# Filler matmuls on the TensorEngine during the routing phase, between output projection and the first expert's gather

A Trainium2 kernel in raw Bass, reviewed for correctness before it was run.

## The reference

~~~python
import numpy as np
import jax, jax.numpy as jnp
from jax import lax
D_MODEL = 1024
BATCH = 1
SEQ = 256
DEPTH = 1
DEC_BATCH = 8
DEC_SEQ = 8
PAST_LEN = 2048
PAGE_SIZE = 128
MIX_WIDTH = D_MODEL
RET_WIDTH = MIX_WIDTH // 2
RET_HEADS = 4
RET_HEAD_DIM = RET_WIDTH // RET_HEADS
MLSTM_WIDTH = MIX_WIDTH - RET_WIDTH
MLSTM_HEADS = 4
MLSTM_HEAD_DIM = MLSTM_WIDTH // MLSTM_HEADS
CONV_WIDTH = 4
CHUNK = 128
ROPE_BASE = 10000.0
N_EXPERTS = 32
TOP_K = 4
D_FF = D_MODEL
SWIGLU_LIMIT = 7.0
SWIGLU_ALPHA = 1.702
EXPERT_BLOCK = 128
N_MOD = 6
EPS = 1e-6
PROJ_SIZES = (RET_WIDTH, RET_WIDTH, RET_WIDTH, RET_WIDTH, 2 * MLSTM_WIDTH, MLSTM_WIDTH, MLSTM_WIDTH, MLSTM_HEADS, MLSTM_HEADS)
PROJ_COLS = sum(PROJ_SIZES)
kernel_name = 'hybrid_retention_mlstm_moe_step'
def rms_norm(x, g):
    xf = x.astype(jnp.float32)
    y = xf * lax.rsqrt(jnp.mean(xf * xf, axis=-1, keepdims=True) + EPS)
    return (y * g.astype(jnp.float32)).astype(x.dtype)
def head_norm(x, g):
    mu = jnp.mean(x, axis=-1, keepdims=True)
    xc = x - mu
    var = jnp.mean(xc * xc, axis=-1, keepdims=True)
    return xc * lax.rsqrt(var + EPS) * g.astype(jnp.float32)
def rotary(x, pos):
    half = x.shape[-1] // 2
    inv_freq = jnp.power(ROPE_BASE, -jnp.arange(half, dtype=jnp.float32) / half)
    ang = pos.astype(jnp.float32)[:, None] * inv_freq[None, :]
    cos = jnp.cos(ang)[None, :, None, :]
    sin = jnp.sin(ang)[None, :, None, :]
    x1, x2 = x[..., :half], x[..., half:]
    return jnp.concatenate([x1 * cos - x2 * sin, x2 * cos + x1 * sin], axis=-1)
def to_chunks(x, L):
    B, T, H = x.shape[:3]
    x = x.reshape((B, T // L, L, H) + x.shape[3:])
    return jnp.moveaxis(x, (1, 2), (0, 3))
def from_chunks(x):
    x = jnp.moveaxis(x, (0, 3), (1, 2))
    B, NC, L, H = x.shape[:4]
    return x.reshape((B, NC * L, H) + x.shape[4:])
def retention(q, k, v, S0, log_gamma):
    T = q.shape[1]
    L = min(CHUNK, T)
    idx = jnp.arange(L, dtype=jnp.float32)
    rel = idx[:, None] - idx[None, :]
    decay = jnp.where(rel >= 0, jnp.exp(log_gamma[:, None, None] * jnp.maximum(rel, 0.0)), 0.0)
    q_decay = jnp.exp(log_gamma[:, None] * (idx + 1.0))[..., None]
    k_decay = jnp.exp(log_gamma[:, None] * (L - 1.0 - idx))[..., None]
    chunk_decay = jnp.exp(log_gamma * L)[:, None, None]
    def step(S, inp):
        qc, kc, vc = inp
        scores = jnp.einsum('bhid,bhjd->bhij', qc, kc) * decay
        out = jnp.einsum('bhij,bhje->bhie', scores, vc) + jnp.einsum('bhid,bhde->bhie', qc * q_decay, S)
        S = chunk_decay * S + jnp.einsum('bhjd,bhje->bhde', kc * k_decay, vc)
        return S, out
    S, out = lax.scan(step, S0, (to_chunks(q, L), to_chunks(k, L), to_chunks(v, L)))
    return S, from_chunks(out)
def mlstm(q, k, v, i_pre, log_f, C0, n0, m0):
    T = q.shape[1]
    L = min(CHUNK, T)
    causal = jnp.tril(jnp.ones((L, L), dtype=bool))
    def step(carry, inp):
        C, n, m = carry
        qc, kc, vc, ic, fc = inp
        b = jnp.cumsum(fc, axis=-1)
        d_log = jnp.where(causal, b[..., :, None] - b[..., None, :] + ic[..., None, :], -jnp.inf)
        inter_log = b + m[..., None]
        m_t = jnp.maximum(inter_log, jnp.max(d_log, axis=-1))
        w_intra = jnp.exp(d_log - m_t[..., None])
        w_inter = jnp.exp(inter_log - m_t)
        s = jnp.einsum('bhid,bhjd->bhij', qc, kc) * w_intra
        num = jnp.einsum('bhij,bhje->bhie', s, vc) + w_inter[..., None] * jnp.einsum('bhid,bhde->bhie', qc, C)
        den = jnp.sum(s, axis=-1) + w_inter * jnp.einsum('bhid,bhd->bhi', qc, n)
        h = num / jnp.maximum(jnp.abs(den), jnp.exp(-m_t))[..., None]
        b_last = b[..., -1]
        w_log = b_last[..., None] - b + ic
        m_new = jnp.maximum(b_last + m, jnp.max(w_log, axis=-1))
        w_k = jnp.exp(w_log - m_new[..., None])[..., None] * kc
        carry_decay = jnp.exp(b_last + m - m_new)
        C = carry_decay[..., None, None] * C + jnp.einsum('bhjd,bhje->bhde', w_k, vc)
        n = carry_decay[..., None] * n + jnp.sum(w_k, axis=2)
        return (C, n, m_new), h
    inputs = (to_chunks(q, L), to_chunks(k, L), to_chunks(v, L), to_chunks(i_pre, L), to_chunks(log_f, L))
    (C, n, m), h = lax.scan(step, (C0, n0, m0), inputs)
    return C, n, m, from_chunks(h)
def causal_conv(x, buf, w, b):
    T = x.shape[1]
    xp = jnp.concatenate([buf.astype(x.dtype), x], axis=1)
    y = b
    for j in range(CONV_WIDTH):
        y = y + w[j] * xp[:, j:j + T]
    return jax.nn.silu(y), xp[:, xp.shape[1] - (CONV_WIDTH - 1):]
def moe(x, w_router, b_router, w_up, b_up, w_down, b_down):
    T, D = x.shape
    logits = (x @ w_router + b_router).astype(jnp.float32)
    top_vals, top_idx = lax.top_k(logits, TOP_K)
    gates = jax.nn.softmax(top_vals, axis=-1)
    flat_e = top_idx.reshape(-1)
    order = jnp.argsort(flat_e)
    sorted_e = flat_e[order]
    tok = order // TOP_K
    counts = jnp.bincount(flat_e, length=N_EXPERTS)
    padded = (counts + EXPERT_BLOCK - 1) // EXPERT_BLOCK * EXPERT_BLOCK
    pad_end = jnp.cumsum(padded)
    pad_start = pad_end - padded
    start = jnp.cumsum(counts) - counts
    dest = pad_start[sorted_e] + (jnp.arange(T * TOP_K) - start[sorted_e])
    n_blocks = -(-(T * TOP_K) // EXPERT_BLOCK) + N_EXPERTS
    cap = n_blocks * EXPERT_BLOCK
    slot_tok = jnp.full((cap,), T, dtype=jnp.int32).at[dest].set(tok.astype(jnp.int32))
    block_e = jnp.minimum(jnp.searchsorted(pad_end, jnp.arange(n_blocks) * EXPERT_BLOCK, side='right'), N_EXPERTS - 1)
    x_pad = jnp.concatenate([x, jnp.zeros((1, D), x.dtype)], axis=0)
    xb = x_pad[slot_tok].reshape(n_blocks, EXPERT_BLOCK, D)
    def expert(args):
        xe, e = args
        hu = xe @ w_up[e] + b_up[e]
        gate = jnp.minimum(hu[:, :D_FF], SWIGLU_LIMIT)
        lin = jnp.clip(hu[:, D_FF:], -SWIGLU_LIMIT, SWIGLU_LIMIT)
        glu = gate * jax.nn.sigmoid(SWIGLU_ALPHA * gate)
        return ((lin + 1.0) * glu) @ w_down[e] + b_down[e]
    yb = lax.map(expert, (xb, block_e))
    y_sorted = yb.reshape(cap, D)[dest]
    weights = gates.reshape(-1)[order]
    out = jax.ops.segment_sum(y_sorted.astype(jnp.float32) * weights[:, None], tok, num_segments=T)
    return out.astype(x.dtype)
def layer(x, pos, c, S_ret, C, n, m, conv_buf, w_mod, b_mod, g_mix, g_ffn, w_in, b_igate, b_fgate, w_conv, b_conv, g_ret, g_mlstm, w_out, w_router, b_router, w_up, b_up, w_down, b_down):
    B, T, D = x.shape
    f32 = jnp.float32
    mod = (jax.nn.silu(c) @ w_mod + b_mod)[:, None, :]
    sh_a, sc_a, gt_a, sh_f, sc_f, gt_f = jnp.split(mod, N_MOD, axis=-1)
    h = rms_norm(x, g_mix) * (1.0 + sc_a) + sh_a
    p = h @ w_in
    cuts = [int(s) for s in np.cumsum(PROJ_SIZES)[:-1]]
    rq, rk, rv, rg, mqk, mv, mo, mi, mf = jnp.split(p, cuts, axis=-1)
    def heads(t, H):
        return t.astype(f32).reshape(B, T, H, -1)
    log_gamma = jnp.log1p(-jnp.exp2(-5.0 - jnp.arange(RET_HEADS, dtype=f32)))
    q_r = rotary(heads(rq, RET_HEADS), pos)
    k_r = rotary(heads(rk, RET_HEADS), pos) * RET_HEAD_DIM ** -0.5
    S_new, y_r = retention(q_r, k_r, heads(rv, RET_HEADS), S_ret.astype(f32), log_gamma)
    y_r = jax.nn.silu(rg.astype(f32)) * head_norm(y_r, g_ret).reshape(B, T, RET_WIDTH)
    qk, conv_new = causal_conv(mqk, conv_buf, w_conv, b_conv)
    mq, mk = jnp.split(qk, 2, axis=-1)
    i_pre = mi.astype(f32) + b_igate.astype(f32)
    log_f = jax.nn.log_sigmoid(mf.astype(f32) + b_fgate.astype(f32))
    C_new, n_new, m_new, y_m = mlstm(heads(mq, MLSTM_HEADS), heads(mk, MLSTM_HEADS) * MLSTM_HEAD_DIM ** -0.5, heads(mv, MLSTM_HEADS), i_pre, log_f, C.astype(f32), n.astype(f32), m.astype(f32))
    y_m = jax.nn.sigmoid(mo.astype(f32)) * head_norm(y_m, g_mlstm).reshape(B, T, MLSTM_WIDTH)
    mixed = jnp.concatenate([y_r, y_m], axis=-1).astype(x.dtype) @ w_out
    x = x + gt_a * mixed
    h2 = rms_norm(x, g_ffn) * (1.0 + sc_f) + sh_f
    x = x + gt_f * moe(h2.reshape(B * T, D), w_router, b_router, w_up, b_up, w_down, b_down).reshape(B, T, D)
    return x, S_new, C_new, n_new, m_new, conv_new
def setup_inputs(seed: int = 0) -> dict:
    key = jax.random.key(seed)
    ks = iter(jax.random.split(key, 32))
    f32 = jnp.float32
    def nrm(shape, scale):
        return jax.random.normal(next(ks), shape, f32) * scale
    return {
        'x_prompt': nrm((BATCH, SEQ, D_MODEL), 1.0),
        'x_sample': nrm((DEC_BATCH, DEC_SEQ, D_MODEL), 1.0),
        'c_prompt': nrm((BATCH, D_MODEL), 1.0),
        'c_sample': nrm((DEC_BATCH, D_MODEL), 1.0),
        'state_ret': nrm((DEPTH, DEC_BATCH, RET_HEADS, RET_HEAD_DIM, RET_HEAD_DIM), 0.5),
        'state_mlstm_c': nrm((DEPTH, DEC_BATCH, MLSTM_HEADS, MLSTM_HEAD_DIM, MLSTM_HEAD_DIM), 0.5),
        'state_mlstm_n': nrm((DEPTH, DEC_BATCH, MLSTM_HEADS, MLSTM_HEAD_DIM), 0.5),
        'state_mlstm_m': nrm((DEPTH, DEC_BATCH, MLSTM_HEADS), 1.0),
        'state_conv': nrm((DEPTH, DEC_BATCH, CONV_WIDTH - 1, 2 * MLSTM_WIDTH), 1.0),
        'w_mod': nrm((DEPTH, D_MODEL, N_MOD * D_MODEL), 0.5 * D_MODEL ** -0.5),
        'b_mod': nrm((DEPTH, N_MOD * D_MODEL), 0.02),
        'g_mix': 1.0 + nrm((DEPTH, D_MODEL), 0.02),
        'g_ffn': 1.0 + nrm((DEPTH, D_MODEL), 0.02),
        'w_in': nrm((DEPTH, D_MODEL, PROJ_COLS), D_MODEL ** -0.5),
        'b_igate': nrm((DEPTH, MLSTM_HEADS), 0.1),
        'b_fgate': jnp.linspace(3.0, 6.0, MLSTM_HEADS, dtype=f32)[None, :] + nrm((DEPTH, MLSTM_HEADS), 0.1),
        'w_conv': nrm((DEPTH, CONV_WIDTH, 2 * MLSTM_WIDTH), CONV_WIDTH ** -0.5),
        'b_conv': nrm((DEPTH, 2 * MLSTM_WIDTH), 0.02),
        'g_ret': 1.0 + nrm((DEPTH, RET_HEADS, RET_HEAD_DIM), 0.02),
        'g_mlstm': 1.0 + nrm((DEPTH, MLSTM_HEADS, MLSTM_HEAD_DIM), 0.02),
        'w_out': nrm((DEPTH, MIX_WIDTH, D_MODEL), MIX_WIDTH ** -0.5),
        'w_router': nrm((DEPTH, D_MODEL, N_EXPERTS), D_MODEL ** -0.5),
        'b_router': nrm((DEPTH, N_EXPERTS), 0.01),
        'w_up': nrm((DEPTH, N_EXPERTS, D_MODEL, 2 * D_FF), D_MODEL ** -0.5),
        'b_up': nrm((DEPTH, N_EXPERTS, 2 * D_FF), 0.02),
        'w_down': nrm((DEPTH, N_EXPERTS, D_FF, D_MODEL), D_FF ** -0.5),
        'b_down': nrm((DEPTH, N_EXPERTS, D_MODEL), 0.02),
        'g_final': 1.0 + nrm((D_MODEL,), 0.02),
    }
def reference(x_prompt, x_sample, c_prompt, c_sample, state_ret, state_mlstm_c, state_mlstm_n, state_mlstm_m, state_conv, w_mod, b_mod, g_mix, g_ffn, w_in, b_igate, b_fgate, w_conv, b_conv, g_ret, g_mlstm, w_out, w_router, b_router, w_up, b_up, w_down, b_down, g_final):
    f32 = jnp.float32
    bp, tp = x_prompt.shape[0], x_prompt.shape[1]
    ts = x_sample.shape[1]
    pos_p = jnp.arange(tp, dtype=jnp.int32)
    pos_s = PAST_LEN + jnp.arange(ts, dtype=jnp.int32)
    zero_ret = jnp.zeros((bp, RET_HEADS, RET_HEAD_DIM, RET_HEAD_DIM), f32)
    zero_c = jnp.zeros((bp, MLSTM_HEADS, MLSTM_HEAD_DIM, MLSTM_HEAD_DIM), f32)
    zero_n = jnp.zeros((bp, MLSTM_HEADS, MLSTM_HEAD_DIM), f32)
    zero_m = jnp.zeros((bp, MLSTM_HEADS), f32)
    zero_conv = jnp.zeros((bp, CONV_WIDTH - 1, 2 * MLSTM_WIDTH), x_prompt.dtype)
    xp, xs = x_prompt, x_sample
    new_p, new_s = [], []
    for l in range(DEPTH):
        lp = (w_mod[l], b_mod[l], g_mix[l], g_ffn[l], w_in[l], b_igate[l], b_fgate[l], w_conv[l], b_conv[l], g_ret[l], g_mlstm[l], w_out[l], w_router[l], b_router[l], w_up[l], b_up[l], w_down[l], b_down[l])
        xp, *st_p = layer(xp, pos_p, c_prompt, zero_ret, zero_c, zero_n, zero_m, zero_conv, *lp)
        xs, *st_s = layer(xs, pos_s, c_sample, state_ret[l], state_mlstm_c[l], state_mlstm_n[l], state_mlstm_m[l], state_conv[l], *lp)
        new_p.append(st_p)
        new_s.append(st_s)
    def stack(states, i):
        return jnp.stack([s[i] for s in states], axis=0)
    y_prompt = rms_norm(xp, g_final)
    y_sample = rms_norm(xs, g_final)
    return (y_prompt, y_sample, stack(new_p, 0), stack(new_p, 1), stack(new_p, 2), stack(new_p, 3), stack(new_p, 4), stack(new_s, 0), stack(new_s, 1), stack(new_s, 2), stack(new_s, 3), stack(new_s, 4))
_drawn_inputs = setup_inputs
def setup_inputs(seed=0):
    import zlib
    import numpy as np
    out = dict(_drawn_inputs(seed))
    spreads = {}
    factors = {'g_ffn': 3.414,
     'g_ret': 7.69,
     'g_mlstm': 8.0,
     'b_router': 5.831,
     'b_up': 8.0,
     'b_down': 33.583,
     'g_final': 9.349}
    for name, (base, spread) in spreads.items():
        noise = np.random.default_rng([zlib.crc32(name.encode()), seed]).standard_normal(out[name].shape)
        drawn = base * np.exp(spread * noise) if base else spread * noise
        out[name] = __import__('jax').numpy.asarray(drawn.astype(out[name].dtype))
    for name, factor in factors.items():
        out[name] = (out[name] * factor).astype(out[name].dtype)
    return out
~~~

## The kernel before

This version passed the check below.

Parts that the change does not touch are left out, as marked.

~~~python
import numpy as np
import concourse.bass as bass
from concourse import mybir
from contextlib import ExitStack
D = 1024
KD = D // 128
SEQ, NSEQ, TS = 256, 8, 8
NTOK = SEQ + NSEQ * TS
NT = 3
ROWS = [128, 128, 64]
H = 4
HD = 128
NE = 32
EPS = 1e-6
SCALE = HD ** -0.5
NEG = -1e30
PAST = 2048
BIG_BLOCK = 128
SIZES = (32, 64, 96, 128)
ROUNDS = -(-NTOK // BIG_BLOCK)
SLOT = 4096
def log_gamma():
    return np.log1p(-np.exp2(-5.0 - np.arange(H, dtype=np.float32))).astype(np.float32)
def constant_tables():
# ... lines 25 to 27 left out
    t["ident"] = np.eye(128, dtype=f)
    t["ones"] = np.ones((128, 128), f)
    low = i[None, :] <= i[:, None]
    same = (i[:, None] // TS) == (i[None, :] // TS)
# ... lines 32 to 54 left out
    t["slots"] = np.tile(np.arange(1, ROUNDS * 128 + 1, dtype=f), (128, 1))
    t["biasrow"] = ((i[:, None] % 32 == np.arange(33)[None, :] % NE) & (i[:, None] // 32 != 1)).astype(f)
    t["eidx"] = np.tile(np.arange(32, dtype=f), (128, 1))
# ... lines 58 to 64 left out
def build(nc, a):
    F32, BF, I32, U32 = mybir.dt.float32, mybir.dt.bfloat16, mybir.dt.int32, mybir.dt.uint32
    ALU, ACT, AX = mybir.AluOpType, mybir.ActivationFunctionType, mybir.AxisListType
    X = AX.X
# ... lines 69 to 71 left out
    with ctx:
        WORDS = 53200
        mem = ctx.enter_context(nc.sbuf_tensor("mem", [128, WORDS], F32))
        psum = ctx.enter_context(nc.psum_tensor("psum", [128, 8, 512], F32))
        def at(off, *shape):
# ... lines 77 to 82 left out
            return v.rearrange(f"p ({' '.join(names)}) -> p {' '.join(names)}",
                               **{k: s for k, s in zip(names, shape)})
        def at_bf(off, *shape):
            n = int(np.prod(shape))
            v = mem[:, off:off + n // 2].bitcast(BF)
# ... lines 88 to 97 left out
        def take(n):
# ... lines 99 to 101 left out
            return o
        const_off = {}
        C0 = cursor[0]
        for k, v in tabs.items():
            const_off[k] = take(v.shape[1])
        CW = cursor[0] - C0
        def K(name, *shape):
            v = tabs[name]
            return at(const_off[name], *(shape or (v.shape[1],)))
        ident = K("ident")
        ones = K("ones")
        cT_off = take(KD * 32)
        cT = at(cT_off, KD, 32)
        P = at_bf(cT_off, NT, 128); bsel = at_bf(cT_off + 192, 128)
        parT = at(take(KD * 32), KD, 32)
        coefA_off = take(KD * 9)
        coefA = at(coefA_off, KD, 9)
        tri_bf = at_bf(coefA_off, 128)
        coefF = at(take(KD * 9), KD, 9)
        stat = at(take(160), 160)
# ... lines 122 to 129 left out
        wg = at(wg_off, KD, 8)
        ones_bf = at_bf(wg_off, 128)
        wr = at(take(KD * NE), KD, NE)
        selS_off = take(4 * 64)
        selS = at(selS_off, 4, 64); bsel_down = at_bf(selS_off, 128)
        pos = at(take(NT * 33), NT, 33)
        gate = at(take(NT * 33), NT, 33)
        route = at_bf(take(NT * NE // 2), NT, NE)
        brout = at(take(NE), NE)
        counts = at(take(35), 35)
# ... lines 140 to 167 left out
        mo = at(o, NT, 512); rg = at(o + 1536, NT, 512); xin = at(o, NT, D)
        h2p = at_bf(o, 3, NT, D); o += 3072
        rq = at(o, NT, 512); crow = at(o, D)
        brow_late = at(o + 1024, 512); modr_late = at(o, 4, 128); nrm = at(o + 512, H, 128); o += 1536
# ... lines 172 to 179 left out
        bias = at(o5 + 3072, 768)
        bias_parts = at_bf(o5 + 3840, 3, 768)
        gt_ = at(o5 + 3072, 2, 512); sg = at(o5 + 4096, 2, 512); li = at(o5 + 5120, 2, 512)
        actT = at(o5 + 6144, KD, 128); bparts = at_bf(o5 + 7168, 3 * D)
        gfin = li; yd_gated = sg; yd_last_gated = gt_
        yd_last = at(2 * SLOT, 2, 512); G_last = at(2 * SLOT + D, NTOK)
# ... lines 186 to 193 left out
        QM = at(o, 2, NSEQ, 72); QMF = at(o, 2, 576); o += 1152
# ... lines 195 to 207 left out
        SMALL, STORES = 7, 6
        LAST_ORDER = (2, 0, 1)
        CLEARED = 1
        BEHIND = 2
        SPLIT = [(0, 0), (1, 0), (0, 1), (2, 0), (1, 1), (0, 2), (2, 1), (1, 2), (2, 2)]
# ... lines 213 to 217 left out
        def S(name):
            if name not in sems:
                sems[name] = ctx.enter_context(nc.semaphore(name))
# ... lines 221 to 223 left out
        UP, DOWN = 4, 4
        DOWN_ORDER = (0, 2, 1, 3)
        PIECES = UP + DOWN
# ... lines 227 to 263 left out
        COL = {"rq": 0, "rk": 512, "rv": 1024, "rg": 1536, "mqk0": 2048, "mqk1": 2560, "mv": 3072, "mo": 3584}
        CH = (["mod0", "mod1", "mod2", "mod3", "mqk0", "mod4", "mqk1", "mod5", "rq", "mod10", "rk", "mod11",
               "mv", "rv", "rg", "mo", "mod6", "mod7", "mod8", "mod9", "out0", "out1"])
        NCH = len(CH)
        USES = [len(range(c, NCH, 4)) for c in range(4)]
# ... lines 269 to 274 left out
        BANKS = 6
        OUTS = ["c", "mod0"] + [f"xnT{k}" for k in range(4)] + ["mod1"] + [f"xnT{k}" for k in range(4, KD)]
# ... lines 277 to 293 left out
        Q = {n: q for q, n in enumerate(OUTS)}
        NQ = len(OUTS)
        TURN_BANKS = (6, 7, 0, 1, 0, 1, 4, 5)
        GATE_ROWS = {4: 0, 5: 1, 10: 2, 11: 3}
        GATES_IN = 3
        GROUPS = [(0, 0), (1, 0), (0, 1), (1, 1), (0, 2), (1, 2)]
# ... lines 300 to 320 left out
                    rows = a["gate_rows"].rearrange("r (n u c) -> r n u c", n=4, u=4)
                    for u in range(4):
                        sp.dma_start(rows[:, :, u, :], gst[32 * u:32 * u + 32]).then_inc(S("gates_out"), 16)
                    sp.wait_ge(S("gates_out"), 16 * 4)
                    sp.dma_start(gateF_p, a["gate_rows"][0:1, D:2 * D].to_broadcast([128, D])).then_inc(S("gates_in"), 16)
                    sp.dma_start(gateA_p, a["gate_rows"][0:1, 0:D].to_broadcast([128, D])).then_inc(S("gates_in"), 16)
                    sp.dma_start(gateF_s[0:64, :], a["gate_rows"][1:1 + NSEQ, D:2 * D].unsqueeze(1).to_broadcast([NSEQ, TS, D]))                        .then_inc(S("gates_in"), 16)
                if n == 18:
                    sp.wait_ge(S("evacuated"), Q["rT7"] + 1)
                    sp.dma_start(brow_late[0:12, :], a["b_mod"][0].rearrange("(n c) -> n c", n=12)).then_inc(S("brow_in"), 16)
                if n == 6:
                    sp.dma_start(at(C0 + 128, CW - 128), a["tables"][:, 128:CW]).then_inc(S("more_tables_in"), 16)
                    selectors = a["selectors"].rearrange("p (u t) -> p u t", u=4)
                    sp.dma_start(selS, selectors[:, :, SEQ:NTOK]).then_inc(S("sel_in"), 16)
                    sp.dma_start(wg.rearrange("p k n -> p (k n)"), a["gate_cols"]).then_inc(S("small_in"), 16)
                    sp.dma_start(wr.rearrange("p k n -> p (k n)"), a["router_rows"]).then_inc(S("small_in"), 16)
                    sp.dma_start(igf[:, 0:4], a["b_igate"][0].partition_broadcast(128)).then_inc(S("small_in"), 16)
                    sp.dma_start(igf[:, 4:8], a["b_fgate"][0].partition_broadcast(128)).then_inc(S("small_in"), 16)
                    sp.dma_start(brout, a["b_router"][0].partition_broadcast(128)).then_inc(S("small_in"), 16)
                    sp.dma_start(m0all[:, :, :], a["state_mlstm_m"][0].partition_broadcast(128)).then_inc(S("small_in"), 16)
                    sp.dma_start(m0tok[0:NSEQ * TS, :], a["state_mlstm_m"][0].unsqueeze(1).to_broadcast([NSEQ, TS, H]))\
                        .then_inc(S("small_in"), 16)
                if n >= 4:
                    sp.wait_ge(used[n % 4], n // 4)
                load_chunk(sp, n)
            for c in (2, 3):
                sp.wait_ge(used[c], USES[c])
            for i in range(2, 2 * H):
                load_state(i)
            def load_up(e, c):
                src = a["w_up"][0][e, 256 * c:256 * c + 256, :].rearrange("(p h) n -> p h n", h=2)
                sp.dma_start(up_slot(c, 2, 2 * D), src).then_inc(piece_in[c], 16)
            def load_down(e, c):
                src = a["w_down"][0][e, 256 * c:256 * c + 256, :].rearrange("(p h) n -> p h n", h=2)
                sp.dma_start(down_slot(c, 2, D), src).then_inc(piece_in[UP + c], 16)
            def load_ups(e, it):
                for c in range(UP):
                    sp.wait_ge(piece_done[c], it)
                    load_up(e, c)
            def load_last(its):
                for i, c in enumerate(DOWN_ORDER):
                    sp.wait_ge(piece_done[i // 2], its)
                    src = a["w_down"][0][NE - 1, 256 * c:256 * c + 256, :].rearrange("(p h) n -> p h n", h=2)
                    sp.dma_start(last_slot(i, 2, D), src).then_inc(S(f"last{c}_in"), 16)
            def load_downs(e, it):
                for c in range(DOWN):
                    sp.wait_ge(piece_done[UP + c], it)
                    load_down(e, c)
            for i in range(2 * H):
                sp.wait_ge(S("carriedS"), i + 1)
                dst = a["c_s"] if i >= H else a["ret_s"]
                sp.dma_start(dst[0][:, i % H].rearrange("b d e -> d b e"), S0(i)[:, :, 0:HD]).then_inc(S("S0_out"), 16)
            sp.wait_ge(S("S0_out"), 16 * 2 * H)
            for c in (2, 3, 4, 5, 0, 1):
                if c < 4:
                    sp.wait_ge(used[c], USES[c])
                elif c == 5:
                    sp.wait_ge(S("y_ready"), len(GROUPS))
                    sp.wait_ge(S("state_out"), 16 * STORES)
                if c < UP:
                    load_up(0, c)
                else:
                    load_down(0, 2 * c - 8)
                    load_down(0, 2 * c - 7)
            load_ups(1, 1)
            with sp.Fori(2, NE) as e:
                load_ups(e, e)
                load_downs(e - 1, e - 1)
            sp.wait_ge(S("counts_ready"), 1)
            most = sp.value_load(counts_i[0:1, NE + 2:NE + 3], min_val=0, max_val=NTOK)
            def store_rows():
                for i, t in enumerate(LAST_ORDER):
                    sp.wait_ge(S("y_final"), i + 1)
                    dst = a["y_prompt"][0][128 * t:128 * t + 128] if t < 2 \
                        else a["y_sample"].rearrange("b t d -> (b t) d")
                    sp.dma_start(dst, x2[0:ROWS[t], t, :]).then_inc(S("y_out"), 16)
            with sp.If(most <= BIG_BLOCK):
                load_last(NE)
                store_rows()
            with sp.Else():
                with sp.Fori(1, ROUNDS) as r:
                    load_ups(0, r * NE)
                    load_downs(NE - 1, r * NE - 1)
                    with sp.Fori(1, NE) as e:
                        load_ups(e, r * NE + e)
                        load_downs(e - 1, r * NE + e - 1)
                load_last(NE * ROUNDS)
                store_rows()
            sp.wait_ge(S("y_out"), 16 * 3)
            sp.wait_ge(S("state_out"), 16 * STORES)
        @block.tensor
        def _(pe):
            def bank_free(q):
                if q >= BANKS:
                    pe.wait_ge(S("evacuated"), q - BANKS + 1)
            def take_chunk(n):
                pe.wait_ge(loaded[n % 4], 16 * (n // 4 + 1))
                return slot8(n % 4)
            pe.wait_ge(S("tables_in"), 16)
            pe.wait_ge(S("c_silu"), 1)
            for k in range(KD):
                last = pe.transpose(psum[:, 0, 32 * k:32 * k + 9], crow[0:9, 128 * k:128 * k + 128], ident[0:9, 0:9])
            last.then_inc(S("projected"), 1)
            def mod_product(n, bank, rows):
                m = int(CH[n][3:])
                w = take_chunk(n)
                for k in range(KD):
                    for t in range(4):
                        last = pe.matmul(psum[32 * t:32 * t + 32, bank, 0:128], cT[:, k, :],
                                         w[:, k, 128 * t:128 * t + 128], start=(k == 0), stop=False)
                last.then_inc(used[n % 4], 1)
                for t in range(4):
                    last = pe.matmul(psum[32 * t:32 * t + 32, bank, 0:128], ident[0:12, m:m + 1].to_broadcast([12, 32]),
                                     rows[0:12, 128 * t:128 * t + 128], start=False, stop=True)
                return last
            def mod_rows(name, n):
                q = Q[name]
                bank_free(q)
                pe.wait_ge(S("brow_in"), 16)
                mod_product(n, q % BANKS, brow).then_inc(S("projected"), 1)
            def late_mod_rows(j):
                pe.wait_ge(S("brow_in"), 32)
                mod_product(16 + j, j % 2, brow_late).then_inc(S("late_rows"), 1)
            def mod_transposed(n):
                q = Q[f"modT{n}"]
                bank_free(q)
                pe.wait_ge(S("evacuated"), Q[f"mod{n}"] + 1)
                pe.transpose(psum[:, q % BANKS, 0:128], modr[:, n, :], ident).then_inc(S("projected"), 1)
            def cumulate():
                pe.wait_ge(S("logf_ready"), 1)
                for t in range(NT):
                    n = ROWS[t]
                    tri = K("tri") if t < 2 else K("triS")
                    pe.matmul(psum[0:n, 6, 4 * t:4 * t + 4], tri[0:n, 0:n], gt["fpre"][0:n, t, :], start=True, stop=True)
                for t in range(2):
                    last = pe.matmul(psum[:, 6, 12 + 4 * t:16 + 4 * t], ones, gt["fpre"][:, t, :], start=True, stop=True)
                last.then_inc(S("cumsum_done"), 1)
            def spread(t, row):
                n = ROWS[t]
                pe.wait_ge(S("diag_ready"), 2 * t + row + 1)
                pe.matmul(psum[0:128 if row else n, 6 + row, 0:H * n], ones[0:n, 0:128 if row else n], tmpA_v(n),
                          start=True, stop=True).then_inc(S("spread"), 1)
            def gate_rows():
                pe.wait_ge(S("sel_in"), 16)
                pe.wait_ge(S("evacuated"), Q["mod11"] + 1)
                bank_free(Q["gateA_s"])
                for n in range(2):
                    for u in range(4):
                        v = u // 2
                        c = 256 * n + 128 * (u % 2)
                        last = pe.matmul(psum[64 * v:64 * v + 64, Q["gateA_s"] % BANKS, c:c + 128], selS[:, u, :],
                                         gst[:, n, :], start=True, stop=True)
                last.then_inc(S("projected"), 1)
            SPREADS = {("mv", 0): (0, 0), ("mv", 1): (0, 1), ("mv", 2): (1, 0), ("rv", 0): (1, 1),
                       ("rv", 1): (2, 0), ("rv", 2): (2, 1)}
            def scores(g):
                kind, t = GROUPS[g]
                n = ROWS[t]
                src = qkT if kind else rT
                if g >= 2:
                    pe.wait_ge(S("sT_ready"), g - 1)
                    pe.wait_ge(S("late_copied"), g - 1)
                for h in range(H):
                    last = pe.matmul(psum[0:n, g % 2, n * h:n * h + n], src[:, H + h, tok(t)],
                                     src[:, h, tok(t)], start=True, stop=True)
                last.then_inc(S("scored"), 1)
            pe.wait_ge(S("evacuated"), 1)
            def turn_input(k):
                q = Q[f"xnT{k}"]
                bank_free(q)
                for t in range(NT):
                    last = pe.transpose(psum[:, q % BANKS, tok(t)], xin[0:ROWS[t], t, 128 * k:128 * k + 128],
                                        ident[0:ROWS[t], 0:ROWS[t]])
                last.then_inc(S("projected"), 1)
            mod_rows("mod0", 0)
            pe.wait_ge(S("xn_ready"), 3)
            for k in range(4):
                turn_input(k)
            mod_rows("mod1", 1)
            for k in range(4, KD):
                turn_input(k)
            pe.wait_ge(S("params_in"), 16 * 7)
            q = Q["par"]
            bank_free(q)
            for k in range(KD):
                last = pe.transpose(psum[:, q % BANKS, 32 * k:32 * k + 32], prow[0:32, 128 * k:128 * k + 128],
                                    ident[0:32, 0:32])
            last.then_inc(S("projected"), 1)
            pe.wait_ge(S("params_in"), 16 * 7)
            q = Q["nstate"]
            bank_free(q)
# ... lines 512 to 609 left out
            def intra(g):
# ... lines 611 to 616 left out
                for h in range(H):
                    v = vaug[0:n, t, h, :] if kind else rv[0:n, t, 128 * h:128 * h + 128]
                    last = pe.matmul(psum[0:n, 2 + h // 2, 129 * (h % 2):129 * (h % 2) + w], sT[0:n, h, 0:n], v,
                                     start=True, stop=True)
                last.then_inc(S("intra_done"), 1)
            def inter_prompt(kind):
# ... lines 623 to 625 left out
                for h in range(H):
                    last = pe.matmul(psum[:, 4 + h // 2, 129 * (h % 2):129 * (h % 2) + w],
                                     src[:, h, tok(1)], Cst[:, kind, h, 0:w], start=True, stop=True)
                last.then_inc(S("inter_done"), 1)
            def state_prompt(g):
# ... lines 631 to 636 left out
                for h in range(H):
                    v = vaug[:, t, h, :] if kind else rv[:, t, 128 * h:128 * h + 128]
                    last = pe.matmul(psum[:, 6 + h // 2, 129 * (h % 2):129 * (h % 2) + w],
                                     kt[:, t, 128 * h:128 * h + 128], v, start=True, stop=True)
                last.then_inc(S("state_done"), 1)
            def inter_sample(i):
# ... lines 643 to 653 left out
            def state_sample(i):
# ... lines 655 to 663 left out
                for u in range(2):
                    rows = slice(32 * u, 32 * u + 32)
                    last = pe.matmul(psum[:, 6 * (1 - i % 2) + u, :], kt[rows, 2, 128 * h:128 * h + 128],
                                     vmask(i)[rows].rearrange("p b e -> p (b e)"), start=True, stop=True)
                return last
            def normaliser_sample(h):
                return pe.matmul(psum[:, 2 + h % 2, 384 + NSEQ * h:384 + NSEQ * h + NSEQ],
                                 km[0:64, 2, 128 * h:128 * h + 128], K("seqmask")[0:64, :], start=True, stop=True)
            pe.wait_ge(S("evacuated"), Q["mo_1"] + 1)
            pe.wait_ge(S("W_in"), NT)
# ... lines 674 to 707 left out
            turn_mixed(2)
            turn_mixed(3)
            for c in (0, 1):
                take_chunk(20 + c)
            def out_product(t, u, ks=range(KD)):
                i = 2 * t + u
                w = slot8((20 + u) % 4)
                if i >= 2:
                    pe.wait_ge(S("residual"), i - 1)
                for k in ks:
                    if t < 2:
                        last = pe.matmul(psum[:, 6 + u, :], hT[:, k, tok(t)], w[:, k, :],
                                         start=(k == 0), stop=(k == KD - 1))
                        continue
                    for v in range(2):
                        last = pe.matmul(psum[64 * v:64 * v + 64, 6 + u, 0:256], hT[:, k, tok(t)],
                                         w[:, k, 256 * v:256 * v + 256], start=(k == 0), stop=(k == KD - 1))
                if ks[-1] == KD - 1:
                    last.then_inc(S("outproj"), 1)
            def turn_normed(t):
                n = ROWS[t]
                pe.wait_ge(S("xn2_ready"), t + 1)
                if t:
                    pe.wait_ge(S("h2_ready"), t)
                for k in range(KD):
                    last = pe.transpose(flat(0, D)[:, 128 * k:128 * k + n], yfin[0:n, t, 128 * k:128 * k + 128],
                                        ident[0:n, 0:n])
                last.then_inc(S("xn2_turned"), 1)
            def route_tile(t):
                pe.wait_ge(S("h2_ready"), t + 1)
                if t:
                    pe.wait_ge(S("lgT_ready"), t)
                for k in range(KD):
                    last = pe.matmul(psum[0:32, 4, tok(t)], wr[:, k, :], hT[:, k, tok(t)],
                                     start=(k == 0), stop=(k == KD - 1))
                last.then_inc(S("routerT"), 1)
            def turn_logits(t):
                n = ROWS[t]
                pe.wait_ge(S("lgT_ready"), t + 1)
                if t:
                    pe.wait_ge(S("logits_biased"), t)
                pe.transpose(psum[0:n, 5, 32 * t:32 * t + 32], lgT[0:32, tok(t)], ident[0:32, 0:32])\
                    .then_inc(S("logits"), 1)
            def turn_rows(t):
                pe.wait_ge(S("h2_ready"), t + 1)
                if t == 1:
                    pe.wait_ge(S("part0"), t)
                    pe.wait_ge(S("rest0"), t)
                if t == 2:
                    pe.wait_ge(S("residual"), 6)
                for k in range(KD):
                    last = pe.transpose(rows_of(t)[0:ROWS[t], 128 * k:128 * k + 128], hT[:, k, tok(t)], ident)
                last.then_inc(S("h2_rows"), 1)
            def place_tile(t):
                n = ROWS[t]
                pe.wait_ge(S("route_ready"), t + 1)
                pe.wait_ge(S("logits_biased"), NT)
                for s in range(t):
                    pe.matmul(psum[0:n, 5, 128 + 32 * t:160 + 32 * t], ones_bf[:, 0:n], route[:, s, :],
                              start=(s == 0), stop=False)
                pe.matmul(psum[0:n, 5, 128 + 32 * t:160 + 32 * t], tri_bf[0:n, 0:n], route[0:n, t, :],
                          start=(t == 0), stop=True)
                pe.matmul(psum[:, 0, 0:32], ones_bf[0:n, :], route[0:n, t, :], start=(t == 0),
                          stop=(t == NT - 1)).then_inc(S("places"), 1)
            pe.wait_ge(S("evac2"), H)
            out_product(0, 0, range(H))
            out_product(0, 1, range(H))
            pe.wait_ge(S("combined"), 6)
            pe.transpose(psum[0:32, 2, 0:128], nT[:, 1, :], ident)
            pe.transpose(psum[0:4, 2, 128:256], Cst[:, 1, :, HD], ident).then_inc(S("n_rows"), 1)
            pe.wait_ge(S("late_copied"), 4)
            for j in range(4):
                last = pe.transpose(psum[:, 3, 128 * j:128 * j + 128], modr_late[:, j, :], ident)
            last.then_inc(S("late_turned"), 1)
            pe.wait_ge(S("y_ready"), 6)
            for k in range(H, KD):
                turn_mixed(k)
            pe.wait_ge(S("evac2"), KD)
            pe.wait_ge(S("n_copied"), 1)
            pe.wait_ge(S("late_in_place"), 1)
            out_product(0, 0, range(H, KD))
            out_product(0, 1, range(H, KD))
            out_product(1, 0)
            turn_normed(0)
            out_product(1, 1)
            route_tile(0)
            turn_rows(0)
            turn_logits(0)
            out_product(2, 0)
            turn_normed(1)
            pe.wait_ge(S("outproj"), 5)
            pe.nop().then_inc(used[0], 1)
            out_product(2, 1)
            pe.wait_ge(S("outproj"), 6)
            pe.nop().then_inc(used[1], 1)
            route_tile(1)
            turn_rows(1)
            turn_normed(2)
            turn_logits(1)
            route_tile(2)
            turn_logits(2)
            turn_rows(2)
            for t in range(NT):
                place_tile(t)
            def gather_first():
                pe.wait_ge(S("h2p_zero"), 1)
                pe.wait_ge(S("P_ready"), 1)
                for b in range(2):
                    pe.matmul(psum[:, 4 + b, :], h2p[64:128, 0, 2, 0:128], h2p[64:128, 0, 2, 0:512],
                              start=True, stop=False)
                for part in range(3):
                    for t in range(NT):
                        pe.wait_ge(S(f"part{part}"), t + 1)
                        for k in range(KD):
                            last = pe.matmul(psum[:, 4 + k // 4, 128 * (k % 4):128 * (k % 4) + 128],
                                             h2p[:, part, t, dealt(k)], P[:, t, :],
                                             start=False, stop=(part == 2 and t == NT - 1 and k % 4 == 3))
                last.then_inc(S("gathered"), 1)
            def gather(i, count, turned, e=None):
                def products(slots):
                    pe.wait_ge(S("P_ready"), i + 1)
                    for k in range(KD):
                        for part in range(3):
                            for t in range(NT):
                                last = pe.matmul(psum[:, 4 + k // 4, 128 * (k % 4):128 * (k % 4) + slots],
                                                 h2p[:, part, t, dealt(k)], P[:, t, 0:slots],
                                                 start=(part == 0 and t == 0), stop=(part == 2 and t == NT - 1))
                    last.then_inc(S("gathered"), 1)
                if turned is not None:
                    pe.wait_ge(S("actT_ready"), turned)
                if count is None:
                    products(128)
                    return
                with pe.If(e < NE - 1):
                    with pe.If(count <= 64):
                        products(64)
                    with pe.Else():
                        products(128)
                    pe.nop()
                with pe.Else():
                    pe.nop().then_inc(S("gathered"), 1)
            def up_products(slots, weights):
                if slots in (32, 96):
                    w = weights.rearrange("p (l n) -> p l n", l=2)
                    return [(psum[32 * q:32 * q + 32, g, :], slice(32 * g, 32 * g + 32), w[:, :, 256 * q:256 * q + 256])
                            for g in range(slots // 32) for q in range(4)]
                if slots == 64:
                    return [(psum[64 * q:64 * q + 64, lin, :], slice(0, 64),
                             weights[:, D * lin + 512 * q:D * lin + 512 * q + 512])
                            for lin in range(2) for q in range(2)]
                return [(psum[:, b, :], slice(0, 128), weights[:, 512 * b:512 * b + 512]) for b in range(4)]
            def up(ig, it, slots):
                pe.wait_ge(S("xg_ready"), ig + 1)
                for c in range(UP):
                    pe.wait_ge(piece_in[c], 16 * (it + 1))
                    for h in range(2):
                        for out, cols, moving in up_products(slots, up_slot(c, 2, 2 * D)[:, h, :]):
                            last = pe.matmul(out, xg[:, 2 * c + h, cols], moving, start=(c + h == 0), stop=False)
                    last.then_inc(piece_done[c], 1)
                pe.wait_ge(S("bsel_ready"), it + 1)
                for out, cols, moving in up_products(slots, bparts[:, 0:2 * D]):
                    last = pe.matmul(out, bsel[:, cols], moving, start=False, stop=True)
                last.then_inc(S("up_done"), 1)
            def turn_activations(it, slots):
                pe.wait_ge(S("act_ready"), it + 1)
                for j in range(KD * slots // 128):
                    last = pe.transpose(flat(4, D)[:, 128 * j:128 * j + 128],
                                        gt_.rearrange("p u (w i h) -> p u w h i", w=2, h=2)[:, j // 4, j // 2 % 2, j % 2, :],
                                        ident)
                last.then_inc(S("act_turned"), 1)
            def down(it, slots, meanwhile=None):
                end = meanwhile is not None
                def place(c, *shape):
                    return last_slot(DOWN_ORDER.index(c), *shape) if end else down_slot(c, *shape)
                home = 0 if end else UP
                tiles = 1 if slots == 96 else 128 // slots
                pieces = KD // tiles
                pe.wait_ge(S("actT_ready"), it + 2)
                pe.wait_ge(S("bsel_down_ready"), it + 1)
                for u in range(2):
                    pe.matmul(psum[0:slots, 6 + u, :], bsel_down[:, 0:slots],
                              bparts[:, 2 * D + 512 * u:2 * D + 512 * u + 512], start=True, stop=False)
                last = [None] * DOWN
                for j in range(pieces):
                    if end and j == pieces // 2:
                        meanwhile()
                    for u in range(2):
                        for q in range(tiles):
                            piece = q * pieces + j
                            c = piece // 2
                            if slots == 96:
                                turned = actT.rearrange("p j s -> p (j s)")[:, 0:8 * slots] \
                                    .rearrange("p (j s) -> p j s", j=KD)[:, piece, :]
                            else:
                                turned = actT[:, j, slots * q:slots * q + slots]
                            if last[c] is None:
                                if end:
                                    pe.wait_ge(S(f"last{c}_in"), 16)
                                else:
                                    pe.wait_ge(piece_in[UP + c], 16 * (it + 1))
# ... lines 908 to 912 left out
            def scatter(it, t):
                for u in range(2):
                    out = psum[:, (2, 0)[t] + u, :] if t < 2 else psum[64 * u:64 * u + 64, 3, :]
                    last = pe.matmul(out, G[:, tok(t)], yd[:, u, :], start=True, stop=True)
                last.then_inc(S("scattered"), 1)
            def turn_weights(n, bank):
# ... lines 919 to 961 left out
            def last_expert(its, count):
                turn_weights(its, 1)
                def scatter_before():
                    pe.wait_ge(S("G_ready"), its + 1)
                    pe.wait_ge(S("y_copied"), its + 1)
                    for u in range(2):
                        pe.matmul(psum[64 * u:64 * u + 64, 0, :], G[:, tok(2)], yd[:, u, :], start=True, stop=False)
                    pe.wait_ge(S("y_gated"), 2)
                    for t in range(2):
                        for u in range(2):
                            pe.matmul(psum[:, 2 + 2 * t + u, :], G[:, tok(t)], yd_gated[:, u, :], start=True, stop=False)
                pe.wait_ge(S("y_copied"), its + 1)
                by_size(pe, count, lambda slots: down(its - 1, slots, scatter_before))
                pe.wait_ge(S("G_ready"), its + 2)
                for u in range(2):
                    pe.wait_ge(S("y_copied"), its + 2 + u)
                    last = pe.matmul(psum[64 * u:64 * u + 64, 0, :], G_last[:, tok(2)], yd_last[:, u, :], start=False, stop=True)
                last.then_inc(S("last_scattered"), 1)
                pe.wait_ge(S("y_gated"), 4)
                for t in range(2):
                    for u in range(2):
                        last = pe.matmul(psum[:, 2 + 2 * t + u, :], G_last[:, tok(t)], yd_last_gated[:, u, :], start=False, stop=True)
                    last.then_inc(S("last_scattered"), 1)
            gather_first()
# ... lines 986 to 1002 left out
        def _(act):
# ... lines 1004 to 1067 left out
            DST = {"rq": rq, "rk": rk, "rv": rv, "rg": rg, "mo": mo}
# ... lines 1069 to 1258 left out
            def expert(r, e, it, count, count_next):
                take_up(r * (NE + 1) + e, it, count, count_next)
                copy_weights(it)
                by_size(act, count, lambda slots: copy_turned(it, slots, True))
                act.copy(yd.rearrange("p u n -> p (u n)"), flat(6, D)).then_inc(S("y_copied"), 1)
            def last_expert(its):
# ... lines 1265 to 1308 left out
        def _(pool):
# ... lines 1310 to 1374 left out
            pool.tensor_copy(tri_bf, K("tri"))
            pool.tensor_copy(ones_bf, ones).then_inc(S("P_zero"), 1)
            pool.wait_ge(S("stateS_done"), 2 * H)
            pool.wait_ge(S("P_zero"), 1)
# ... lines 1379 to 1440 left out
        def _(dve):
            step = chained(dve, "dve_step")
            TT, TSC, STT = dve.tensor_tensor, dve.tensor_scalar, dve.scalar_tensor_tensor
# ... lines 1444 to 1925 left out
_OUTS = [("y_prompt", (1, SEQ, D)), ("y_sample", (NSEQ, TS, D)),
# ... lines 1927 to 1930 left out
def kernel(**inputs):
# ... lines 1932 to 1935 left out
    def give(name, v):
        v = np.ascontiguousarray(v)
        arrays[f"in_{name}"] = v
        aps[name] = nc.dram_tensor(f"in_{name}", v.shape, mybir.dt.from_np(v.dtype), kind="ExternalInput").ap()
# ... lines 1940 to 1955 left out
    for name, shape in _OUTS:
        aps[name] = nc.dram_tensor(f"out_{name}", shape, mybir.dt.float32, kind="ExternalOutput").ap()
    aps["gate_rows"] = nc.dram_tensor("gate_rows", (32, 2 * D), mybir.dt.float32, kind="Internal").ap()
# ... lines 1959 to 1962 left out
~~~

## The change

The TensorEngine waits on other engines several times between the output projection and the first expert's gather, and its clock falls back to half rate when it idles. The change adds a helper `fill(n)` that issues `n` small bf16 matmuls whose result nobody reads. They take the constant `ones` table as both operands and write columns of PSUM bank 5 that the router's logits and places do not use. Calls with counts sized to each gap keep the array busy, so that the gather and the first expert start at full clock.

~~~diff
--- before.py
+++ after.py
@@ -412,8 +412,12 @@
         def _(pe):
             def bank_free(q):
                 if q >= BANKS:
                     pe.wait_ge(S("evacuated"), q - BANKS + 1)
+            def fill(n):
+                busy = at_bf(const_off["ones"], 256)
+                for _ in range(n):
+                    pe.matmul(psum[:, 5, 260:510], busy[:, 0:128], busy[:, 0:250], start=True, stop=True)
             def take_chunk(n):
                 pe.wait_ge(loaded[n % 4], 16 * (n // 4 + 1))
                 return slot8(n % 4)
             pe.wait_ge(S("tables_in"), 16)
@@ -799,17 +803,24 @@
             pe.nop().then_inc(used[0], 1)
             out_product(2, 1)
             pe.wait_ge(S("outproj"), 6)
             pe.nop().then_inc(used[1], 1)
+            fill(8)
             route_tile(1)
             turn_rows(1)
+            fill(12)
             turn_normed(2)
             turn_logits(1)
+            fill(9)
             route_tile(2)
+            fill(2)
             turn_logits(2)
             turn_rows(2)
             for t in range(NT):
+                if t == 2:
+                    fill(6)
                 place_tile(t)
+            fill(12)
             def gather_first():
                 pe.wait_ge(S("h2p_zero"), 1)
                 pe.wait_ge(S("P_ready"), 1)
                 for b in range(2):
~~~

## The check

The check is the build for the chip, then a run in the instruction-level simulator with its race detector on. The run must end, and the outputs must be finite and agree with the reference within bounds. The ways it can end:

A. it passes
B. a data race: two accesses to the same memory (SBUF, PSUM or DRAM) that nothing orders, a PSUM bank conflict among them
C. a semaphore race: a wait that different increments can meet, or an increment or clear that is not ordered with a wait and can change what the wait sees
D. deadlock or hang: instructions wait on each other for ever, whether the build finds the cycle, the simulator stops, or the run times out
E. NaN or inf turns up in an output or on the way
F. wrong values: finite, but they differ from the reference by more than the check allows
G. a read of memory that was never written or still holds another tile's data, or an access out of bounds
H. the build refuses the kernel: no space, an operand or instruction that the hardware rules do not allow, or a check of the builder such as low-precision accumulation
I. the chip stops the program with an error

## The review, before the run

**What is added.** Each `fill` matmul writes `psum[:, 5, 260:510]` on all 128 partitions with `start=True, stop=True`. It has no wait and no increment. There are 8+12+9+2+6+12 = 49 of them, all outside `Fori` loops.

**Operands: safe.** `at_bf(const_off["ones"], 256)` covers 128 fp32 words, which is exactly the `ones` table. Read as bf16, 1.0 becomes the pair 0 and 1, so every product is finite. `busy[:, 0:128]` and `busy[:, 0:250]` stay inside the view. PE already reads `ones` in `cumulate` and `spread`, long after the tables arrive. No visible line overwrites it, and Pool only reads it for `ones_bf`.

**Shape: safe.** The output is 250 fp32 columns inside one 512-column bank. bf16 operands into fp32 PSUM are already used by `place_tile`.

**Written-bits: safe.** `start=True` clears the bits of all of bank 5, but no group is open there at any call. `place_tile(t)` opens and closes its bank 5 group within one call. The group left open across tiles is `psum[:, 0, 0:32]` in bank 0. `gather_first` starts bank 5 again with its own `start=True`.

**Values: safe.** Logits use columns 0:96 and places use 128:224, so 260:510 overwrites nothing live. The last `turn_mixed`, which uses bank 5 through `TURN_BANKS`, is followed by `pe.wait_ge(S("evac2"), KD)`.

**Semaphores: safe.** No count changes. PE only reaches later waits a little later.

**Bank 5 against its readers: not closed.** The Trainium skill's PSUM page says a PE write and a Vector or Scalar access to one bank and quadrant conflict even at disjoint columns. The old code keeps to that rule in this phase:
- `turn_logits(t)` has `pe.wait_ge(S("logits_biased"), t)`, although tiles use different columns.
- `place_tile` has `pe.wait_ge(S("logits_biased"), NT)` before it writes columns 128 and up.
- `route_tile` has `pe.wait_ge(S("lgT_ready"), t)` for disjoint columns of bank 4.

These waits serve no byte overlap. They protect the bank, and `fill` has none of them.

Call by call:
- `fill(8)` and the first `fill(12)` follow `turn_logits(0)`. The only PE wait on `logits_biased >= 1` comes later, inside `turn_logits(1)`. The intervening waits (`xn2_ready`, `residual`, `h2_ready`) might order the logits read through the reader's program order, but that code is not shown.
- `fill(9)` comes directly after `turn_logits(1)`. That transpose increments `logits` to 2 and releases the reader of `psum[:, 5, 32:64]`. PE goes straight on to write bank 5, and nothing orders the two. At 250 columns a matmul takes about 0.1 µs warm or 0.2 µs cold, so nine last about 1 to 2 µs, long enough to meet the read.
- `fill(2)` precedes the `logits_biased >= 2` wait in `turn_logits(2)`. `route_tile(2)` waits only for `h2_ready` and `lgT_ready`.
- `fill(6)` follows `place_tile(1)`. It is harmless only if places are read after all three tiles.
- The last `fill(12)` follows `place_tile(2)`, whose final matmul raises `places` to 3. The reader of columns 128:224 then runs while PE writes columns 260:510. The wait that used to keep PE off bank 5, `pe.wait_ge(S("P_ready"), 1)`, is inside `gather_first`, after the fill.

Other banks offer no simple escape: 0 and 1 hold `turn_normed`, 4 the router, and 6 and 7 the projection.

**Least trusted place.** `fill(9)` after `turn_logits(1)` and `fill(12)` before `gather_first` deserve the least trust. The change survives only if the detector compares bytes rather than banks, and the old waits argue against that.

A 0.25, B 0.68, C 0.01, D 0.01, E 0.01, F 0.01, G 0.01, H 0.01, I 0.01

Forecast: B

## The result

The version failed with a data race.

~~~text
PsumBankConflict: PSUM bank conflict (core 0): PE WRITE(psum) and the earlier DVE READ(psum) both use PSUM bank 5, partitions 0-31, and nothing orders them: the earlier instruction is DVE instruction #342 and engine PE is only synchronized with DVE instructions through #341. Two engines may not access one 2048-byte PSUM bank within the same 32-partition quadrant at the same time, reads included and whether or not their bytes overlap (here partitions 0-127 on DVE and 0-127 on PE): the bank is one single-ported RAM per partition and the hardware does not arbitrate. On trn2 the NEFF runs to completion and NRT reports TRAINIUM_NC_ERROR_TYPE_PSUM_COLLISION (NRT_EXEC_COMPLETED_WITH_ERR, code 1004), a colliding read can return corrupted data and a colliding Activation or DVE write is mostly dropped; measured for every pairing of a PE write, an Activation read or write and a DVE read or write in one block, clean across quadrants and across banks. Order the two with a semaphore wait, or put them on different banks. (neuron-cc's scheduler fences such pairs, in a pass concourse does not run; Tile serializes the accesses to each PSUM bank.)
Prior Instruction I-5134 : DVE TensorTensor wait:S[logits]>=1 out=[dt.float32@mem_set+29209:[[53200, 128], [1, 32]]] in=[dt.float32@psum_set+2560:[[4096, 128], [1, 32]], dt.float32@mem_set+29019:[[53200, 128], [1, 32]]] op=AluOpType.add  update:S[logits_biased]++1
Current Instruction I-1692 :  PE Matmult out=[dt.float32@psum_set+2820:[[4096, 128], [1, 250]]] in=[dt.bfloat16@mem_set+49408:[[106400, 128], [1, 250]], dt.bfloat16@mem_set+49408:[[106400, 128], [1, 128]]] start_tensor_calc=True stop_tensor_calc=True tile_size=(128, 128) tile_position=(0, 0) 
~~~

## The repair

A later version passed the same check. Against the failing version:

~~~diff
--- before.py
+++ after.py
@@ -407,22 +407,22 @@
                 load_last(NE * ROUNDS)
                 store_rows()
             sp.wait_ge(S("y_out"), 16 * 3)
             sp.wait_ge(S("state_out"), 16 * STORES)
         @block.tensor
         def _(pe):
             def bank_free(q):
                 if q >= BANKS:
                     pe.wait_ge(S("evacuated"), q - BANKS + 1)
-            def fill(n):
+            def fill(n, bank):
                 busy = at_bf(const_off["ones"], 256)
                 for _ in range(n):
-                    pe.matmul(psum[:, 5, 260:510], busy[:, 0:128], busy[:, 0:250], start=True, stop=True)
+                    pe.matmul(psum[:, bank, 260:510], busy[:, 0:128], busy[:, 0:250], start=True, stop=True)
             def take_chunk(n):
                 pe.wait_ge(loaded[n % 4], 16 * (n // 4 + 1))
                 return slot8(n % 4)
             pe.wait_ge(S("tables_in"), 16)
             pe.wait_ge(S("c_silu"), 1)
             for k in range(KD):
                 last = pe.transpose(psum[:, 0, 32 * k:32 * k + 9], crow[0:9, 128 * k:128 * k + 128], ident[0:9, 0:9])
             last.then_inc(S("projected"), 1)
             def mod_product(n, bank, rows):
@@ -798,34 +798,35 @@
             turn_rows(0)
             turn_logits(0)
             out_product(2, 0)
             turn_normed(1)
             pe.wait_ge(S("outproj"), 5)
             pe.nop().then_inc(used[0], 1)
             out_product(2, 1)
             pe.wait_ge(S("outproj"), 6)
             pe.nop().then_inc(used[1], 1)
-            fill(8)
+            pe.wait_ge(S("residual"), 5)
+            fill(8, 6)
             route_tile(1)
             turn_rows(1)
-            fill(12)
+            fill(12, 6)
             turn_normed(2)
             turn_logits(1)
-            fill(9)
+            fill(9, 6)
             route_tile(2)
-            fill(2)
+            fill(2, 6)
             turn_logits(2)
             turn_rows(2)
             for t in range(NT):
                 if t == 2:
-                    fill(6)
+                    fill(6, 1)
                 place_tile(t)
-            fill(12)
+            fill(12, 1)
             def gather_first():
                 pe.wait_ge(S("h2p_zero"), 1)
                 pe.wait_ge(S("P_ready"), 1)
                 for b in range(2):
                     pe.matmul(psum[:, 4 + b, :], h2p[64:128, 0, 2, 0:128], h2p[64:128, 0, 2, 0:512],
                               start=True, stop=False)
                 for part in range(3):
                     for t in range(NT):
                         pe.wait_ge(S(f"part{part}"), t + 1)
~~~

## Why

**The two instructions.** The tool names a Vector-engine read at `psum_set+2560`, 32 columns on 128 partitions. One bank is 512 fp32 words, so 2560 is bank 5, column 0. That is the slice `turn_logits(0)` writes, `psum[0:n, 5, 32 * t:32 * t + 32]` with t = 0. The instruction waits for `logits>=1` and raises `logits_biased`.

The other instruction is a PE matmul at `psum_set+2820` with 250 columns. 2820 − 2560 = 260, so it is the added line `pe.matmul(psum[:, 5, 260:510], ...)`. The bytes are disjoint; the bank and the quadrants are the same.

**Order of events.**
1. `turn_logits(0)` writes bank 5 and increments `logits`. That releases the Vector add.
2. PE goes on through `out_product(2, 0)`, `turn_normed(1)` and `out_product(2, 1)` to `fill(8)`, then `route_tile(1)`, `turn_rows(1)` and `fill(12)`.
3. Only afterwards does PE reach the wait inside `turn_logits(1)`, `pe.wait_ge(S("logits_biased"), t)` with t = 1.

The add itself raises `logits_biased`, so any PE instruction after that wait is ordered behind it. The reported matmul therefore belongs to `fill(8)` or to the first `fill(12)`; the message does not say which. The waits PE had passed covered the Vector engine only "through #341", and the read is #342. Before the change, `turn_logits(1)` made the next PE write to bank 5 that the code shown names (the banks of `rows_of(1)` are left out), and its wait covered the read.

**Other calls.** The message shows one conflict, so it says nothing about the other fills. By the code, `fill(9)` directly follows `turn_logits(1)`, which releases tile 1's reader. `fill(2)` comes before the next wait on `logits_biased`. The last `fill(12)` comes before the wait on `P_ready`. Whether these would have been reported is not run.

**The repair.** The `bank` argument takes every fill off bank 5, which alone removes the reported pair. The other parts make the new banks safe:
- `pe.wait_ge(S("residual"), 5)` covers bank 6. `out_product(2, 0)` is product i = 4 and writes bank `6 + u` = 6. By the existing rule `pe.wait_ge(S("residual"), i - 1)`, product i + 2 may reuse the bank once `residual` reaches i + 1. For i = 4 the same count gives 5, which drains bank 6.
- From `turn_rows(2)` on, the fills use bank 1. `turn_normed` fills banks 0 and 1 through `flat(0, D)`, and PE has by then waited for `h2_ready` >= 3 in `route_tile(2)`. `place_tile` already writes bank 0 after the same wait.

The switch after `turn_rows(2)` fits `rows_of(2)` lying in banks 6 and 7, as its wait for `residual` 6 suggests, but `rows_of` is left out.

This is a cure: the fills now write banks whose last reader PE has waited for. The fill counts, operands and columns are unchanged, so none of them had to change to pass the check. What the fills or the new wait do to speed is not shown.

## On a chip

Yes, it can do harm on a chip: the Trainium skill's PSUM page says a PE write and a Vector read in one bank and quadrant at the same time raise a collision error (status 1004) and can corrupt the read, even at disjoint columns. Here the logits read could suffer, and with it the choice of experts. Whether the two overlap in time on hardware was not run.

## The review in hindsight

The forecast was right. The deciding step was reading the existing waits as protection for the whole bank ("These waits serve no byte overlap. They protect the bank, and `fill` has none of them") and then noting that the only PE wait on `logits_biased >= 1` comes after `fill(8)` and the first `fill(12)`.

It put its least trust in `fill(9)` and the last `fill(12)`, while the report fell on one of the two earlier calls. It had left those open because code not shown might have ordered them, which was fair.

One real flaw is "Other banks offer no simple escape". That treated banks as busy for the whole phase without asking when each is drained. `pe.wait_ge(S("residual"), i - 1)` shows bank 6 free once `residual` reaches 5, and `h2_ready` >= 3 frees bank 1. The repair uses exactly these two.

## What to carry to other kernels

A dummy matmul whose result nobody reads is still a PSUM write. It needs the same ordering against every Vector or Scalar access to its bank and quadrants as a real one, however far apart the columns are. When adding such work, list for each call the last Vector or Scalar access to the chosen bank and find the wait PE has already passed that covers it. If that wait comes later in PE's code, choose a bank already drained or add the wait first. Check also that the next Vector or Scalar access to that bank and quadrants is ordered after the added matmuls, for instance by waiting for an increment on the last of them or on a later PE matmul or transpose (an increment on a bare `pe.nop()`, with no PE wait or explicit drain before it that covers them, does not do), and that no accumulation group is open in the bank on the quadrants they write, since `start=True` clears its written-bits.
